# A change to a kernel

A Trainium2 kernel in raw Bass. Each change is traced through the code before it is run; then its result is given, and at the end why.

## The inputs

From the reference program:

~~~python
D_MODEL = 1024
BATCH = 1
SEQ = 512
DEPTH = 2
HEAD_DIM = 64
BLOCK = 128
A_HEADS = 8
A_KV = 2
WINDOW = 128
B_HEADS = 8
B_KV = 2
GRID_W = 64
C_WIDTH = 512
C_GROUPS = 4
C_GROUP_DIM = C_WIDTH // C_GROUPS
CHUNK = 128
N_BRANCH = 3
BRANCH_WIDTH = 512
ROPE_THETA = 10000.0
MEM_LEN = 256
X_HEADS = 4
X_HEAD_DIM = 128
X_WIDTH = X_HEADS * X_HEAD_DIM
D_FF = 2816
CONV_W = 3
ALPHA = (2 * DEPTH) ** 0.25
BETA = (8 * DEPTH) ** -0.25
LN_EPS = 1e-5
RMS_EPS = 1e-6
A_Q_W = A_HEADS * HEAD_DIM
A_KV_W = A_KV * HEAD_DIM
B_Q_W = B_HEADS * HEAD_DIM
B_KV_W = B_KV * HEAD_DIM
IN_SIZES = (A_Q_W, A_KV_W, A_KV_W, B_Q_W, B_KV_W, B_KV_W, 2 * C_WIDTH, N_BRANCH * D_MODEL)
D_IN = sum(IN_SIZES)
N_EVEN = (DEPTH + 1) // 2
N_ODD = DEPTH // 2
EPS = 1e-6
A_HEADS_2 = 4
A_WIDTH = D_MODEL // 2
HEAD_DIM_2 = A_WIDTH // A_HEADS_2
IDX_HEADS = 16
IDX_DIM = 64
TOPK_MAX = 256
Q_BLOCK = 128
ROPE_THETA_2 = 500000.0
POOL_WINDOWS = (2, 4, 8, 16)
B_WIDTH = D_MODEL - A_WIDTH
IN_AB = sum(AB_SIZES)
def setup_inputs(seed=0):
    out = dict(first_inputs(seed))
    for name, value in second_inputs(seed + 1).items():
        if name != "x":
            out[name + "_2"] = value
    return out
def setup_inputs(seed=0):
    import zlib
    import numpy as np
    out = dict(_drawn_inputs(seed))
    spreads = {}
    factors = {'b_gate': 3.674,
     'a_sink': 8.0,
     'b_q_gain': 8.0,
     'b_k_gain': 8.0,
     'c_ln_g': 7.98,
     'c_ln_b': 7.997,
     'c_bs': 8.0,
     'f_conv_b': 4.037,
     'norm_cross_2': 8.0,
     'norm_mem_2': 5.796,
     'a_q_norm_2': 8.0,
     'a_k_norm_2': 8.0,
     'conv_b_in_2': 5.536,
     'conv_dw_b_2': 3.269,
     'conv_ln_b_2': 6.31,
     'cross_q_norm_2': 8.0,
     'cross_k_norm_2': 8.0}
    for name, (base, spread) in spreads.items():
        noise = np.random.default_rng([zlib.crc32(name.encode()), seed]).standard_normal(out[name].shape)
        drawn = base * np.exp(spread * noise) if base else spread * noise
        out[name] = __import__('jax').numpy.asarray(drawn.astype(out[name].dtype))
    for name, factor in factors.items():
        out[name] = (out[name] * factor).astype(out[name].dtype)
    return out
~~~

## The kernel

This version passes the check below. Parts that the changes do not touch are left out, as marked.

~~~python
import numpy as np
import concourse.bass as bass
from concourse import mybir
from contextlib import ExitStack
F32 = mybir.dt.float32
F32R = mybir.dt.float32r
ALU = mybir.AluOpType
ACT = mybir.ActivationFunctionType
AX = mybir.AxisListType
S = 512
D = 1024
NT = 4
# ... lines 13 to 39 left out
NR = 5
LOOK = 4
HEAD = 4
# ... lines 43 to 57 left out
class Events:
    def __init__(self, known, handles):
        self.known, self.handles = known, handles
        self.at, self.n = {}, dict.fromkeys(SEMS, 0)
    def up(self, sem, *names, by=1):
        self.n[sem] += by
        for name in names:
            assert name not in self.at, name
            self.at[name] = (sem, self.n[sem])
        return self.handles[sem], by
# ... lines 68 to 74 left out
class Engine:
    def __init__(self, e):
        self.e, self.seen = e, {}
    def wait_ge(self, handle, value):
        if value and self.seen.get(str(handle), 0) < value:
            self.seen[str(handle)] = value
            if self.e is not DRY:
                self.e.wait_ge(handle, value)
# ... lines 83 to 89 left out
class Gemm:
    def __init__(self, si, kind, tag, nk, pieces, op, orient, nout, gain=None, per=None, width=S, base=0):
        self.si, self.kind, self.tag, self.nk, self.pieces, self.op = si, kind, tag, nk, tuple(pieces), op
        self.orient, self.nout, self.gain, self.width, self.base = orient, nout, gain, width, base
        self.cols = sum(p[3] - p[2] for p in self.pieces)
        self.per = per or max(1, 1024 // self.cols)
        self.nu = -(-nk // self.per)
        self.unit, self.grp = {}, []
    def ks(self, u):
        return range(u * self.per, min(self.nk, u * self.per + self.per))
# ... lines 100 to 111 stand in the diff
        return 2 * c, len(self.chunks[c])
    def slot_of(self, q, pair):
        return self.slot[q, 0 if pair in self.chunks[0] else 1]
class Att:
    def __init__(self, name, si, nh, dv, wide, keys, group=None):
        self.name, self.si, self.nh, self.dv, self.wide, self.keys = name, si, nh, dv, wide, keys
        self.per = 512 // dv
        group = group or nh
        self.items = [(t, c * group + q) for c in range(nh // group) for t in range(NT) for q in range(group)]
        self.no = {}
def drive(*gens):
    live = [[g, r] for g, r in gens]
    while live:
        for item in list(live):
            for _ in range(item[1]):
                try:
                    next(item[0])
                except StopIteration:
                    live.remove(item)
                    break
# ... lines 132 to 140 left out
def beside(main, *others):
    for _ in main:
        for g, r in others:
            for _ in range(r):
                next(g, None)
def chain(*fs):
# ... lines 147 to 154 stand in the diff
        self.free = [(i, None) for i in range(8)]
# ... lines 156 to 162 stand in the diff
    def add(self, *item):
        self.items.append(item)
    def take(self):
        b, before = self.free.pop(0)
        self.bank.append(b)
        self.prev.append(before)
        return len(self.bank) - 1
    def give(self, g):
        self.free.append((self.bank[g], g))
# ... lines 172 to 179 stand in the diff
        if self.hold:
            self.hold = False
            self.prefetch(len(self.units) - 1)
    def use(self, desc):
        self.units.append(desc)
        self.prefetch(len(self.units) - 1)
        return len(self.units) - 1
    def gemm(self, G, evac, head=False, tail=None, fine=False):
        G.grp = [self.take() for _ in range(G.nout)]
        outs = list(range(G.nout))
        steps, q = [], min(HEAD, G.nu)
# ... lines 191 to 194 left out
                    steps.append(("turn", tiles[-1]))
# ... lines 196 to 206 left out
        elif fine:
            half = G.nout // 2
            steps = [(u, outs[a:a + half], None) for u in range(G.nu) for a in (0, half)]
        else:
            steps = [(u, outs, None) for u in range(G.nu)]
# ... lines 212 to 215 left out
        for j, s in enumerate(steps):
# ... lines 217 to 226 left out
            u, os_, part = s
# ... lines 228 to 239 left out
    def ev(self, G):
        def evac(o):
# ... lines 242 to 245 left out
        for _ in range(n):
# ... lines 247 to 260 left out
            self.step_rest()
            yield
    def turn_upto(self, t):
# ... lines 264 to 272 stand in the diff
        self.leave(t)
        self.norm(si, t)
    def turn_x(self, si, t):
        for j in (0, 4):
            g = self.take()
            self.add("turn_x", si, t, j, g)
            self.give(g)
    def norm(self, si, t):
        if si <= 5:
            self.add("ln", si, t)
        if si >= 5:
            self.add("rms", si, t)
    def residual(self, si, name, idx, nk, op, norm=True, first=True, base=0):
        for hf in range(2):
            pieces = ((name, idx, hf * 512, hf * 512 + 512),)
# ... lines 288 to 291 left out
            if si == 11:
                for t in range(NT):
                    self.add("store", 0, t)
                def last(t):
                    self.add("ev", G, t)
                    self.give(G.grp[t])
# ... lines 298 to 304 stand in the diff
                elif t == 2:
                    self.turn_x(si, 0)
                    self.leave(2)
                else:
                    late = [("ln", si, 2), ("turn", si, 2), ("norm", si, 3)] if si in (2, 5) else \
                        [("ln", si, 2), ("norm", si, 3), ("turn", si, 2)]
                    self.rest = [("turn", si, 1)] + late + [("turn", si, 3)]
            yield from self.gemm(G, None, tail=tail)
# ... lines 313 to 380 stand in the diff
            for u in range(halves[0].nu):
                for G in halves:
                    ks = G.ks(u)
# ... lines 384 to 399 left out
        self.rest = [("turn", si, 1), ("norm", si, 2), ("norm", si, 3), ("turn", si, 2), ("turn", si, 3)]
    def attend(self, A, put, hold=False):
        n = len(A.items)
        grp, later, no = {}, [], 0
# ... lines 404 to 428 left out
        self.held = [f for _, f in later]
# ... lines 430 to 456 left out
        si = 3 * l
# ... lines 458 to 546 left out
        for _ in range(len(AA.items)):
            for steps in (first, normed, pb):
                next(steps, None)
        for _ in range(6):
# ... lines 551 to 553 left out
        for n, _ in enumerate(second):
# ... lines 555 to 564 left out
    def cross1(self, l):
        si = 3 * l + CROSS
        self.add("gb_loads", si)
        G = Gemm(si, "xk", l, 8, (("x_wkv", l, 0, 512),), "mem", "F", 4, width=256)
        self.step_rest()
        for _ in self.gemm(G, self.ev(G)):
            self.step_rest()
        G = Gemm(si, "xv", l, 8, (("x_wkv", l, 512, 1024),), "mem", "T", 2)
        for _ in self.gemm(G, self.ev(G)):
            self.step_rest()
        G = Gemm(si, "xq", l, 8, (("x_wq", l, 0, 512),), "x", "F", 4)
        drive((self.gemm(G, self.ev(G)), 1))
        A = Att(("X", l), si, 4, 128, 256, lambda t: (0, 2))
        drive((self.attend(A, self.put(A), True), 1))
        self.by_tiles(si, "x_wo", l, 4, "att")
    def ffn(self, si, l):
# ... lines 581 to 587 stand in the diff
                G = Gemm(si, "up1", (l, m), 8, pieces, "x", "F", 4)
            else:
# ... lines 590 to 616 stand in the diff
        n_iq, n_ik, n_q, n_u = [0, 0], [0], [0, 0], [0]
        scored, turned, pro, picked = set(), set(), set(), {0}
        def part(kind, tag, c0, c1, orient="T", nout=4, head=False, count=None):
            G = Gemm(si, kind, tag, 8, (("w_in_ab_2", 0, c0, c1),), "x", orient, nout, gain=gain,
                     per=8 if nout == 1 else None)
            ev = self.ev(G)
            def evac(o):
                ev(o)
                if count is not None:
                    count[0 if len(count) == 1 else tag] += 1
            return self.gemm(G, evac, head=head)
# ... lines 628 to 720 left out
        products = chain(lambda: part("ik", 0, 3072, 3152, "F", 1, count=n_ik),
                         lambda: part("iq", 1, 2560, 3072, count=n_iq), project)
        side = chain(keys, lambda: queries(0), lambda: scores(0), lambda: queries(1), lambda: scores(1), turns)
        chooser, pool = choose(), pools()
        for _ in products:
# ... lines 726 to 740 left out
        for n, _ in enumerate(self.residual(si, name, idx, 8, op)):
# ... lines 742 to 747 left out
        si = CONVMOD
# ... lines 749 to 853 left out
        for evac in later:
# ... lines 855 to 857 left out
        si = 6 + 3 * l + CROSS
        name, op, n, gain = (("cross_wk_2", "mem", 2, "n_mem") if j < 2 else ("cross_wq_2", "x", 4, "n_cross"))
        G = Gemm(si, "craw", (l, j), 8, ((name, l, j % 2 * 512, j % 2 * 512 + 512),), op, "T", n, gain=(gain, l * 8))
        ev = self.ev(G)
# ... lines 862 to 866 left out
        si = 6 + 3 * l + CROSS
# ... lines 868 to 909 left out
        self.ins, self.out = ins, out
        self.parked = nc.dram_tensor("park", (S, D), F32, kind="Internal").ap()
        sb = lambda n, s, d=F32: ctx.enter_context(nc.sbuf_tensor(n, s, d))
        self.x = sb("x", [128, NT, D])
        self.xh, self.xl = sb("xh", [128, 8, S], F32R), sb("xl", [128, 8, S], F32R)
# ... lines 915 to 919 left out
        self.st = sb("st", [128, 320])
# ... lines 921 to 955 left out
        self.wd = u(4096, 6144).rearrange("p (q b c) -> p q b c", q=3, b=4)
        self.zx = [u(10368 + 768 * q, 768) for q in range(2)]
        self.hh, self.hl = (a[:, :, :].rearrange("p k s -> p (k s)") for a in (self.ah, self.al))
# ... lines 959 to 961 left out
        self.sc = t4(u(6656, 2048))
# ... lines 963 to 1012 left out
    def z(self, si, pair):
        return self.u(pair % 2 * 2048 if si < 6 else pair % 3 * 1024, 1024)
    def hid(self, side, pair, b, n):
        a = pair % 3 * 1792 + b * 256
        return side[:, a:a + n]
# ... lines 1018 to 1062 left out
def tensor_program(m, sc, ev, pe):
# ... lines 1064 to 1070 left out
    def mm(G, u, outs, part, fin):
# ... lines 1072 to 1077 left out
        for o in outs:
# ... lines 1079 to 1082 left out
            tiles = [o] if G.orient == "T" else range(c0 // 128, c1 // 128)
            for kk, k in enumerate(G.ks(u)):
                xh, xl, kb = m.xh, m.xl, k
                if G.op == "x":
                    if G.si == 0:
                        pe.wait_ge(*ev["xt", k])
                    else:
                        for t in tiles:
                            pe.wait_ge(*ev["xs", G.si, t, k // 4 * 4])
                elif G.op == "mg":
                    pe.wait_ge(*ev["merged", G.si, k])
                elif G.op == "mem":
                    pe.wait_ge(*ev["mem", G.si])
# ... lines 1096 to 1102 stand in the diff
                            pe.wait_ge(*ev["os", (("A", "B")[G.base // 4], G.si // 3), 0, t])
                    elif G.op == "att":
                        pe.wait_ge(*ev["os", ("X", G.si // 3), 0, o])
# ... lines 1106 to 1124 left out
                    opened.add(g)
            names = [("grp", g)] if end else []
            if o == outs[-1] and fin:
# ... lines 1128 to 1137 stand in the diff
                begin(g)
            if q in AFTER:
                pe.wait_ge(*ev["sev", F.si, F.ph, AFTER[q], tt])
            for kk, pair in enumerate(F.chunks[c]):
                pe.wait_ge(*ev["hid", F.si, pair])
                a = slice(tt * 128, tt * 128 + 128)
                hh, hl = (m.hid(side, pair, LEFT[q], 256)[:, a] for side in (m.hh, m.hl))
                wh, wl = (side[:, j % NR, kk * 512:kk * 512 + 512] for side in (m.wh, m.wl))
                whole = c == len(F.chunks) - 1 and kk == len(F.chunks[c]) - 1
                for n, (lw, rw) in enumerate(((hh, wh), (hh, wl), (hl, wh))):
# ... lines 1148 to 1154 stand in the diff
    def turn_x(si, t, j, g):
        ps = begin(g)
        pe.wait_ge(*ev["d_cst"])
        src = m.slot(si, t) if si >= 6 else m.x[:, t, :]
        pe.wait_ge(*ev["xn" if si >= 6 else "ln", si, t])
        for q in range(4):
            i = pe.e.transpose(ps[:, tile(q)], src[:, tile(j + q)], ident)
        i.then_inc(*ev.up("pe_at", ("grp", g), ("turned", si, t, j)))
    def qk_turn(l, br, t, part, g):
# ... lines 1164 to 1174 left out
        i.then_inc(*ev.up("pe_at", ("grp", g), ("qk_turned", l, br, t, part)))
    def qk(A, i, g):
# ... lines 1177 to 1181 left out
        if name in "AB":
# ... lines 1183 to 1186 left out
            pairs = [(both, k[name][:, h // 4, k0 * 128:k1 * 128]) for k in (m.khigh, m.klow)]
        elif name == "X":
            pe.wait_ge(*ev["xk", l, h])
            pe.wait_ge(*ev["xq", l, h])
            pairs = [(m.xqT[:, h, tile(t)], m.xkT[:, h, :])]
        elif name == "M":
# ... lines 1193 to 1195 left out
            pairs = [(m.mqT[0][:, h, tile(t)], m.mqT[1][:, h, 0:w])]
        else:
# ... lines 1198 to 1200 left out
            pairs = [(m.cqT[:, 2 * h + q, tile(t)], m.ckT[:, 2 * h + q, :]) for q in range(2)]
        for q, (lw, rw) in enumerate(pairs):
            ins = pe.e.matmul(ps[:, 0:w], lw, rw, start=q == 0, stop=q == len(pairs) - 1)
# ... lines 1204 to 1345 left out
    def c_turn(l, j, t, g):
# ... lines 1347 to 1351 left out
        i.then_inc(*ev.up("pe_at", ("grp", g), ("c_turned", l, j, t)))
    does = dict(mm=mm, smm=smm, turn_x=turn_x, qk_turn=qk_turn, qk=qk, pt=pt, pv=pv, oput=oput, chunk=chunk, iq_turn=iq_turn,
# ... lines 1354 to 1358 left out
def scalar_program(m, sc, ev, act):
    bk = m.bk
    def psum(g):
        act.wait_ge(*ev["grp", g])
# ... lines 1363 to 1365 left out
    def xt(q):
        act.wait_ge(*ev["d_xt", q])
        act.e.activation(m.xh[:, q, :], m.u(q * 512, 512), ACT.Copy).then_inc(*ev.up("x_hi", ("xt_hi", q)))
    def split_seven(j):
        _, F, q, c = sc.units[j]
        act.wait_ge(*ev["used", j - NR])
        for pair in F.chunks[c]:
            act.wait_ge(*ev[(COMBO[q], F.si, pair) if q in COMBO else ("d_sw", F.si, pair)])
        n = F.at(c)[1]
# ... lines 1375 to 1380 stand in the diff
            .then_inc(*ev.up("x_hi", ("hid_hi", si, pair)))
    def split(j):
        if j not in sc.raw:
            return split_seven(j)
        k0, nk, pieces, gain = sc.units[j]
# ... lines 1386 to 1388 left out
        if j >= NR:
            act.wait_ge(*ev["used", j - NR])
# ... lines 1391 to 1399 left out
    def turn_x(si, t, j, g):
        ps = psum(g)
        act.e.activation(m.xh[:, j:j + 4, tile(t)], four(ps), ACT.Copy).then_inc(*ev.up("x_hi", ("xs_hi", si, t, j)))
    def rms(si, t):
        ss, rs = m.st[:, 240 + t:241 + t], m.st[:, 244 + t:245 + t]
        if si == 5:
            act.wait_ge(*ev["ln", si, t])
# ... lines 1407 to 1418 left out
    def merged(l, ch):
# ... lines 1420 to 1423 left out
    def mem_load(si):
# ... lines 1425 to 1504 left out
        elif G.kind in ("u", "v"):
# ... lines 1506 to 1522 left out
        elif G.kind in ("xk", "xv", "xq") and o % 2:
# ... lines 1524 to 1557 left out
        elif G.kind in ("mv", "mu"):
# ... lines 1559 to 1669 left out
    does = dict(xt=xt, split=split, hid_hi=hid_hi, turn_x=turn_x, rms=rms, merged=merged, mem_load=mem_load, mem2_split=mem2_split,
                head_norm=head_norm, qk_turn=qk_turn, qk=qk, pt=pt, on=on, oput=oput, chunk=chunk, ev=evac,
# ... lines 1672 to 1677 left out
def vector_program(m, sc, ev, dve):
    bk = m.bk
    def psum(g):
        dve.wait_ge(*ev["grp", g])
# ... lines 1682 to 1684 left out
    def heads(a, n):
        return a.rearrange("p (h d) -> p h d", h=n)
    def own():
        dve.wait_ge(*ev.now("dve_ev"))
    def xt(q):
        dve.wait_ge(*ev["xt_hi", q])
        dve.e.tensor_tensor(m.xl[:, q, :], m.u(q * 512, 512), m.xh[:, q, :].bitcast(F32), ALU.subtract) \
            .then_inc(*ev.up("x_lo", ("xt", q)))
    def split_seven(j):
        _, F, q, c = sc.units[j]
        n = F.at(c)[1]
        part = lambda a: a[:, j % NR, 0:n * 512].rearrange("p (k c) -> p k c", k=n)
# ... lines 1697 to 1706 stand in the diff
        w = m.wd[:, F.pairs.index(pair)]
        dst, x, y = {"T1": (1, 1, 0), "T2": (1, 3, 1), "T3": (0, 1, 0), "T4": (2, 2, 1)}[name]
        if name == "T1":
            dve.wait_ge(*ev["d_sw", F.si, pair])
        else:
            dve.wait_ge(*ev["w_lo", F.slot_of({"T2": 5, "T3": 1, "T4": 2}[name], pair)])
            dve.wait_ge(*ev["T1" if name == "T2" else "T2", F.si, pair])
        dve.e.tensor_tensor(w[:, dst, :], w[:, x, :], w[:, y, :], ALU.subtract) \
            .then_inc(*ev.up("dve_ev", (name, F.si, pair)))
    def sev(F, q, tt):
        ps = bk[sc.bank[F.home[HOME[q]][tt]]]
        dve.wait_ge(*ev["grp7", F.si, F.ph, q, tt])
        names = [("sev", F.si, F.ph, q, tt)]
        if q in (2, 3, 7, 4):
            names.append(("free", F.home[HOME[q]][tt]))
# ... lines 1722 to 1738 stand in the diff
        k0, nk, pieces, gain = sc.units[j]
        cols = sum(p[3] - p[2] for p in pieces)
        s, r = j % NR, sc.raw[j] % NRAW
# ... lines 1742 to 1753 left out
    def turn_x(si, t, j, g):
        ps = bk[sc.bank[g]]
        dve.wait_ge(*ev["xs_hi", si, t, j])
        dve.e.tensor_tensor(m.xl[:, j:j + 4, tile(t)], four(ps), m.xh[:, j:j + 4, tile(t)].bitcast(F32), ALU.subtract) \
            .then_inc(*ev.up("x_lo", ("free", g), ("xs", si + 1, t, j)))
    def ln(si, t):
# ... lines 1760 to 1767 stand in the diff
        dve.wait_ge(*ev["d_gb", si, 0])
        dve.e.scalar_tensor_tensor(x, x, mv[:, 0:1], m.gb[:, 0, :], ALU.subtract, ALU.mult).then_inc(*ev.up("dve_ev"))
# ... lines 1770 to 1772 left out
        dve.e.scalar_tensor_tensor(x, x, rs, m.gb[:, 1, :], ALU.mult, ALU.add) \
            .then_inc(*ev.up("dve_ev", ("ln", si, t)))
    def merged(l, ch):
        dve.wait_ge(*ev["merged_hi", 3 * l, ch])
        dve.e.scalar_tensor_tensor(m.xl[:, ch, :], m.mg[:, ch, :], m.c("pw")[:, 15:16], m.xh[:, ch, :].bitcast(F32),
                                   ALU.mult, ALU.subtract).then_inc(*ev.up("x_lo", ("merged", 3 * l, ch)))
    def mem_split(si):
        dve.wait_ge(*ev["mem_hi", si])
        dve.e.tensor_tensor(m.meml, m.mraw(si).rearrange("p (k s) -> p k s", k=8), m.memh.bitcast(F32), ALU.subtract) \
            .then_inc(*ev.up("x_lo", ("mem", si)))
# ... lines 1783 to 1785 left out
    def head_norm(l, t):
# ... lines 1787 to 1789 left out
    def head_scale(l, t):
# ... lines 1791 to 1794 left out
    def rope(l, br, t):
        x1, x2, d1, _, tmp, cos, sin = rope_views(m, br, t)
# ... lines 1797 to 1804 left out
        dve.e.tensor_tensor(tmp[1], x2, sin, ALU.mult).then_inc(*ev.up("dve_ev"))
# ... lines 1806 to 1808 left out
        dve.e.tensor_tensor(d1, tmp[0], tmp[1], ALU.subtract).then_inc(*ev.up("dve_ev", ("rope_v", l, br, t)))
# ... lines 1810 to 1846 left out
            dve.e.tensor_scalar(nm, nm, -1.0, None, ALU.mult).then_inc(*ev.up("dve_ev", ("nm", A.name, i)))
            return
        dve.e.tensor_reduce(nm, ps[:, 0:w], AX.X, ALU.max).then_inc(*ev.up("dve_ev"))
# ... lines 1850 to 1855 left out
        dve.e.tensor_scalar(nm, nm, -scale, None, ALU.mult).then_inc(*ev.up("dve_ev", ("nm", A.name, i)))
# ... lines 1857 to 1863 left out
        dve.e.tensor_copy(dst, ps[:, 0:dst.shape[-1]]).then_inc(*ev.up("dve_ev", ("pT", A.name, i), ("free", g)))
# ... lines 1865 to 1869 left out
            dve.e.tensor_tensor(m.e8, m.sink, nm, ALU.add).then_inc(*ev.up("dve_ev", ("sink_add", A.name, no)))
            dve.wait_ge(*ev["exp", A.name, j])
            dve.wait_ge(*ev["sink_exp", A.name, no])
            dve.e.tensor_tensor(sm, sm, m.e8, ALU.add).then_inc(*ev.up("dve_ev"))
# ... lines 1874 to 1890 left out
        st, mv, rs = (m.st[:, 64 + t * 16 + a:64 + t * 16 + b] for a, b in ((0, 6), (6, 8), (8, 9)))
# ... lines 1892 to 1898 left out
        dve.e.scalar_tensor_tensor(x, x, mv[:, 0:1], m.lg, ALU.subtract, ALU.mult).then_inc(*ev.up("dve_ev"))
# ... lines 1900 to 1902 left out
        dve.e.scalar_tensor_tensor(x, x, rs, m.lb, ALU.mult, ALU.add).then_inc(*ev.up("dve_ev", ("chunk_ln", l, t)))
# ... lines 1904 to 1913 left out
        dve.e.tensor_tensor(mt, mt, m.uT[:, c, :], ALU.mult).then_inc(*ev.up("dve_ev", ("chunk_m", l, c)))
# ... lines 1915 to 1932 left out
                dve.e.tensor_tensor(xs, xs, ps[:, :], ALU.add).then_inc(*ev.up("dve_ev", done, name))
# ... lines 1934 to 1938 left out
            dve.e.tensor_copy(m.qk3[br][:, o, 0:512], psum(g)[:, :]).then_inc(*ev.up("dve_ev", done, ("qk", l, br, o)))
# ... lines 1940 to 1943 left out
            dve.e.tensor_copy(m.v3[br][:, o, :], ps[:, 128:256]).then_inc(*ev.up("dve_ev", done, ("kv", l, br, o)))
# ... lines 1945 to 1961 left out
        elif G.kind in ("xk", "xv", "xq") and o % 2 == 0:
            dst = {"xk": m.xkT, "xv": m.xvm, "xq": m.xqT}[G.kind][:, o, :]
            dve.e.tensor_copy(dst, psum(g)[:, 0:dst.shape[-1]]).then_inc(*ev.up("dve_ev", done, (G.kind, G.tag, o)))
# ... lines 1965 to 1988 left out
            dve.e.tensor_tensor(b, b, ps[:, :], ALU.mult).then_inc(*ev.up("dve_ev", done, ("prod", G.si, f)))
# ... lines 1990 to 1994 left out
                dve.e.tensor_scalar(th, th, 0.5, 0.5, ALU.mult, ALU.add).then_inc(*ev.up("dve_ev", ("th_half", f)))
# ... lines 1996 to 2006 left out
                dve.e.tensor_tensor(m.cgain[1], m.cgain[1], m.cgain[0], ALU.mult).then_inc(*ev.up("dve_ev"))
# ... lines 2008 to 2033 left out
        dve.e.tensor_tensor(q[3], x1, sin, ALU.mult).then_inc(*ev.up("dve_ev"))
        own()
        dve.e.tensor_tensor(x1, q[0], q[1], ALU.subtract)
        dve.e.tensor_tensor(x2, q[2], q[3], ALU.add).then_inc(*ev.up("dve_ev", *names))
# ... lines 2038 to 2050 left out
        dve.e.tensor_tensor(m.ik, ps[:, :, 16:80], rs(64), ALU.mult).then_inc(*ev.up("dve_ev", ("free", g)))
# ... lines 2052 to 2059 left out
        dve.e.tensor_tensor(q[3], x1, sin, ALU.mult).then_inc(*ev.up("dve_ev"))
        own()
        dve.e.tensor_tensor(x1, q[0], q[1], ALU.subtract)
        dve.e.tensor_tensor(x2, q[2], q[3], ALU.add).then_inc(*ev.up("dve_ev"))
# ... lines 2064 to 2072 left out
            dve.e.tensor_scalar(s, r, wv, None, ALU.mult).then_inc(*ev.up("dve_ev", ("acc", n), ("sum", t, h)))
# ... lines 2074 to 2091 left out
        dve.e.tensor_scalar(s, s, -2.0e38, BIG, ALU.is_gt, ALU.mult).then_inc(*ev.up("dve_ev", ("picked", t)))
# ... lines 2093 to 2155 left out
    def conv_out(ch):
        dve.wait_ge(*ev["conv_out_hi", ch])
        dve.e.tensor_tensor(m.al[:, ch, :], m.y[:, ch, :], m.ah[:, ch, :].bitcast(F32), ALU.subtract) \
            .then_inc(*ev.up("x_lo", ("conv_out", ch)))
    def c_norm(l, j, t):
# ... lines 2161 to 2163 left out
        dve.e.tensor_tensor(raw, raw, m.crms(j, t).unsqueeze(2).broadcast_to([128, 2, 256]), ALU.mult) \
            .then_inc(*ev.up("dve_ev", ("c_norm", l, j, t)))
    def c_turn(l, j, t, g):
# ... lines 2167 to 2173 stand in the diff
                conv_start=conv_start, conv0=conv0, conv=conv,
                conv_pe_split=conv_pe_split, conv_join=conv_join, conv_w=conv_w, conv_mu=conv_mu, conv_norm=conv_norm, conv_var=conv_var,
                conv_col=conv_col, conv_rs=conv_rs, conv_out=conv_out, c_norm=c_norm, c_turn=c_turn)
# ... lines 2177 to 2179 left out
def gpsimd_program(m, sc, ev, pool):
    def own():
        pool.wait_ge(*ev.now("pool_ev"))
    def heads(a, n):
        return a.rearrange("p (h d) -> p h d", h=n)
    def rstd(out, var, scale, eps, *names):
        pool.wait_ge(*ev["d_cst"])
        pool.e.tensor_scalar(out, var, scale, eps, ALU.mult, ALU.add).then_inc(*ev.up("pool_ev"))
        own()
        pool.e.tensor_tensor(out, out, m.c("pw")[:, 0:out.shape[-1]], ALU.pow).then_inc(*ev.up("pool_ev", *names))
    def ln(si, t):
# ... lines 2191 to 2209 stand in the diff
    def head_norm(l, t):
        ss = m.st[:, 64 + t * 10:64 + t * 10 + 10]
        pool.wait_ge(*ev["hn_red", l, t])
        rstd(ss, ss, 1.0 / 64, RMS_EPS, ("hn_rs", l, t))
    def head_scale(l, t):
# ... lines 2215 to 2221 left out
        i.then_inc(*ev.up("pool_ev", ("hn_gain", l, t)))
    def rope(l, br, t):
        x1, x2, _, d2, tmp, cos, sin = rope_views(m, br, t)
# ... lines 2225 to 2230 left out
        pool.e.tensor_tensor(tmp[3], x1, sin, ALU.mult).then_inc(*ev.up("pool_ev"))
# ... lines 2232 to 2234 left out
        pool.e.tensor_tensor(d2, tmp[2], tmp[3], ALU.add).then_inc(*ev.up("pool_ev", ("rope_g", l, br, t)))
# ... lines 2236 to 2243 left out
    def chunk_ln(l, t):
# ... lines 2245 to 2247 left out
    def evac(G, o):
# ... lines 2249 to 2260 left out
        pool.e.tensor_tensor(m.mg[:, ch, :], m.mg[:, ch, :], m.tms[((n - 1) * 8 + ch) % 2], ALU.add) \
            .then_inc(*ev.up("pool_ev", ("mg", l, n, ch)))
    def mem2_split(si):
# ... lines 2264 to 2272 left out
    def mq_scale(which, t):
# ... lines 2274 to 2276 left out
        pool.e.tensor_tensor(v, v, m.mgain[which].unsqueeze(1).broadcast_to([128, 4, 128]), ALU.mult) \
            .then_inc(*ev.up("pool_ev", ("mq_gain", which, t)))
    def conv_col(g):
# ... lines 2280 to 2286 stand in the diff
            does[kind](*args)
def sync_program(m, sc, ev, sp):
    ins = m.ins
    def weights(r):
        if r < len(sc.raws):
            _, nk, pieces, _ = sc.units[sc.raws[r]]
            n = nk * sum(p[3] - p[2] for p in pieces)
            sp.e.dma_start(m.wr[:, r % NRAW, 0:n], ins["wpk"][r, :, 0:n]) \
# ... lines 2295 to 2305 stand in the diff
            sp.e.dma_start(m.u(q * 512, 512), ins["xT"][:, q * 512:q * 512 + 512]) \
                .then_inc(*ev.up(f"d_xt{q}", ("d_xt", q), by=16))
            if q < NRAW:
                weights(q)
        sp.e.dma_start(m.cst[:, :], ins["cst"]).then_inc(*ev.up("d_cst", "d_cst", by=16))
        sp.e.dma_start(m.par[:, :], ins["par"]).then_inc(*ev.up("d_par", "d_par", by=16))
    def split(j):
# ... lines 2313 to 2323 left out
    def park(l):
        if l:
            for t in range(NT):
                sp.wait_ge(*ev["ln", 3 * l - 1, t])
                sp.e.dma_start(m.parked[tile(t), :], m.x[:, t, :]).then_inc(*ev.up(f"d_park{t}", ("d_park", l, t), by=16))
    def gb_rows(si):
        l, n = si // 3, si % 3 + 1
        sp.e.dma_start(m.gb[:, 0, :], row(f"ln{n}_g", l, D)).then_inc(*ev.up("d_gb0", ("d_gb", si, 0), by=16))
        sp.e.dma_start(m.gb[:, 1, :], row(f"ln{n}_b", l, D)).then_inc(*ev.up("d_gb1", ("d_gb", si, 1), by=16))
# ... lines 2333 to 2344 left out
    def mem_load(si):
# ... lines 2346 to 2381 left out
    def finish():
        for t in range(NT):
            sp.wait_ge(*ev["d_park", 1, t])
            for hf in range(2):
                sp.wait_ge(*ev["d_out", hf, t])
        sp.e.nop()
# ... lines 2388 to 2455 left out
def lay_out(inputs, plan):
# ... lines 2457 to 2491 left out
    for j, (k0, nk, pieces, _) in enumerate(plan):
        at = 0
        width = sum(p[3] - p[2] for p in pieces)
        dst = pk[j, :, 0:nk * width].reshape(128, nk, width)
# ... lines 2496 to 2516 stand in the diff
           for k, v in arrays.items()}
    out = nc.dram_tensor("out_0", (S, D), _mybir.dt.float32, kind="ExternalOutput").ap()
    emit(nc, ins, out, sc)
    r = _run(nc, [{"in_" + k: v for k, v in arrays.items()}], core_ids=[0])
    return r.results[0]["out_0"].reshape(1, S, D)
~~~

## The check

Each version is built for the chip and then run in the instruction-level simulator with its race detector on. The run must end, and the outputs must be finite and agree with the reference within bounds. A version can fail by a data race, a semaphore race, a deadlock, NaN or inf, wrong values, a read of memory that it has not written, or a refusal by the build. The simulator fills memory that was never written with NaN and refuses most reads of bytes that still belong to an earlier tile.

## Change 1, to the kernel above

~~~diff
--- before.py
+++ after.py
@@ -100,12 +100,13 @@
 LEFT = {1: 0, 5: 4, 2: 2, 6: 5, 3: 6, 7: 1, 4: 3}
 RIGHT = {1: 0, 5: 1, 2: 2, 6: 1, 3: 3, 7: 0, 4: 2}
 COMBO = {5: "T1", 6: "T2", 7: "T3", 4: "T4"}
+ORDER = (1, 2, 5, 6, 3, 7, 4)
 HOME = {1: "a", 6: "a", 7: "a", 5: "b", 3: "b", 2: "c", 4: "d"}
 PART = {1: ((0, 0),), 5: ((1, 1),), 2: ((0, 0),), 6: ((0, 1),), 3: ((0, 1),), 7: ((1, 1), (1, 0)), 4: ((1, 0),)}
 AFTER = {6: 1, 7: 6, 3: 5}
 class Seven:
-    def __init__(self, si, ph, pairs, final):
-        self.si, self.ph, self.pairs, self.final = si, ph, tuple(pairs), final
+    def __init__(self, si, ph, pairs):
+        self.si, self.ph, self.pairs = si, ph, tuple(pairs)
         self.chunks = [self.pairs[:2]] + ([self.pairs[2:]] if len(pairs) > 2 else [])
         self.slot, self.home = {}, {}
     def at(self, c):
@@ -147,8 +148,8 @@
     for f in fs:
         yield from f()
 class Script:
-    def __init__(self, total):
-        self.total = total
+    def __init__(self, plan):
+        self.plan = plan
         self.items, self.units, self.bank, self.prev = [], [], [], []
         self.hold = False
         self.got = {(l, j): 0 for l in range(2) for j in range(4)}
@@ -156,7 +157,7 @@
         self.split = self.rel = 0
         self.rest, self.held = [], []
         self.last_gate, self.last_branch, self.conv_g = {}, {}, None
-        self.soon, self.part = [], None
+        self.soon = []
         self.build()
         self.raws = [j for j, d in enumerate(self.units) if d[0] != "seven"]
         self.raw = {j: r for r, j in enumerate(self.raws)}
@@ -172,8 +173,12 @@
     def prefetch(self, i):
         if self.hold:
             return
-        n = len(self.units) if self.total is None else self.total
-        while self.split < min(i + 1 + LOOK, self.rel + NR, n):
+        units = self.plan or self.units
+        while self.split < min(i + 1 + LOOK, self.rel + NR, len(units)):
+            if units[self.split][0] == "seven":
+                _, F, q, c = units[self.split]
+                for pair in F.chunks[c] if q in COMBO else ():
+                    self.add("combo", F, COMBO[q], pair)
             self.add("split", self.split)
             self.split += 1
     def resume(self):
@@ -264,9 +269,6 @@
         while any(kind == "turn" and tt <= t for kind, _, tt in self.rest):
             self.step_rest()
     def leave(self, t):
-        if self.part is not None:
-            self.out_of(self.part, 4, t - 2)
-            return
         self.add("ev", self.last_res, t)
         self.give(self.last_res.grp[t])
     def close(self, si, t):
@@ -298,7 +300,7 @@
                     self.add("store", 1, t)
                 yield from self.gemm(G, None, tail=last)
                 continue
-            self.last_res, self.part = G, None
+            self.last_res = G
             def tail(t):
                 if t < 2:
                     self.close(si, t)
@@ -313,68 +315,73 @@
     def tick(self):
         if self.soon:
             self.add(*self.soon.pop(0))
-    def out_of(self, F, q, tt):
-        self.add("sev", F, q, tt)
-        if q in (2, 3, 7, 4):
-            self.give(F.home[HOME[q]][tt])
     def seven(self, F):
         n = len(F.chunks)
-        order = [(q, c) for c in range(n) for q in (1, 5, 2)] + [(q, c) for q in (6, 3, 7) for c in range(n)]
-        combos = {(1, 0): (("T2", 0), ("T3", 0)), (5, 0): (("T4", 0),), (2, 0): (("T2", 1), ("T3", 1)),
-                  (1, 1): (("T4", 1),)} if n > 1 else {}
-        def product(q, c, tiles, fin):
+        for q in ORDER:
             if HOME[q] not in F.home:
                 F.home[HOME[q]] = [self.take(), self.take()]
-            if (q, c) not in F.slot:
+            for c in range(n):
                 F.slot[q, c] = self.use(("seven", F, q, c))
-            self.add("smm", F, q, c, tiles, fin)
-            if fin:
+                self.add("smm", F, q, c)
                 self.rel += 1
                 self.prefetch(F.slot[q, c])
-        for q, c in order:
-            product(q, c, (0, 1), True)
-            for name, cc in combos.get((q, c), ()):
-                for pair in F.chunks[cc] if cc < n else ():
-                    self.add("combo", F, name, pair)
-            if c == n - 1:
-                for tt in range(2):
-                    self.out_of(F, q, tt)
-                    if F.final and q == 3:
-                        if F.si == 11:
-                            self.add("store", 0, tt)
-                            self.add("store", 1, tt)
-                        else:
-                            self.norm(F.si, tt)
-                    if F.final and F.si == 11 and q == 7:
-                        self.add("store", 1, tt + 2)
-            self.tick()
+                if c < n - 1:
+                    yield
+            for tt in range(2):
+                self.add("sev", F, q, tt)
+                if q in (2, 3, 7, 4):
+                    self.give(F.home[HOME[q]][tt])
             yield
-        if not F.final:
-            for c in range(n):
-                product(4, c, (0, 1), True)
-                yield
-            for tt in range(2):
-                self.out_of(F, 4, tt)
-            return
-        self.part = F
-        for tt in range(2):
-            for c in range(n):
-                product(4, c, (tt,), tt == 1)
-            if F.si == 11:
-                self.out_of(F, 4, tt)
-                self.add("store", 0, tt + 2)
-            elif tt == 0:
-                self.turn_x(F.si, 0)
+    def last_pairs(self, si, name, l):
+        halves = [Gemm(si, "res", (hf, False, True), 4, ((name, (l, 18), hf * 512, hf * 512 + 512),), "hid", "T", 4,
+                       base=18) for hf in range(2)]
+        self.last_res = halves[1]
+        def part(t, u):
+            for G in halves:
+                if u == 0:
+                    G.grp.append(self.take())
+                    if t == 0:
+                        G.unit[0] = self.use((0, 2, G.pieces, None))
+                elif t == 0:
+                    G.unit[1] = self.use((2, 2, G.pieces, None))
+                self.add("mm", G, u, [t], None, t == NT - 1)
+                if t == NT - 1:
+                    self.rel += 1
+                    self.prefetch(G.unit[u])
+        def finish(t):
+            if si == 11:
+                for hf, G in enumerate(halves):
+                    self.add("ev", G, t)
+                    self.give(G.grp[t])
+                    self.add("store", hf, t)
+                return
+            self.add("ev", halves[0], t)
+            self.give(halves[0].grp[t])
+            if t < 2:
+                self.close(si, t)
+            elif t == 2:
+                self.turn_x(si, 0)
                 self.leave(2)
+        for t in range(2):
+            part(t, 0)
+        yield
+        for t in range(2):
+            part(t, 1)
+            finish(t)
             yield
-        if F.si != 11:
-            late = [("ln", F.si, 2), ("turn", F.si, 2), ("norm", F.si, 3)] if F.si in (2, 5) else \
-                [("ln", F.si, 2), ("norm", F.si, 3), ("turn", F.si, 2)]
-            self.rest = [("turn", F.si, 1)] + late + [("turn", F.si, 3)]
+        for t in range(2, NT):
+            for u in range(2):
+                part(t, u)
+            finish(t)
+            yield
+        if si != 11:
+            late = [("ln", si, 2), ("turn", si, 2), ("norm", si, 3)] if si in (2, 5) else \
+                [("ln", si, 2), ("norm", si, 3), ("turn", si, 2)]
+            self.rest = [("turn", si, 1)] + late + [("turn", si, 3)]
     def by_tiles(self, si, name, idx, nk, op):
         halves = [Gemm(si, "res", (hf, True, True), nk, ((name, idx, hf * 512, hf * 512 + 512),), op, "T", 4)
                   for hf in range(2)]
-        self.last_res, self.part = halves[1], None
+        self.last_res = halves[1]
         for t in range(NT):
             for G in halves:
                 G.grp.append(self.take())
@@ -581,7 +588,7 @@
         one = si < 6
         if one:
             self.add("gb_loads", si)
-        up = "f_w_up" if one else None
+        up, down = ("f_w_up", "f_w_down") if one else (None, "ffn_w_down_2")
         def ups(m):
             if one:
                 pieces = ((up, l, m * 128, m * 128 + 256), (up, l, (m + FT) * 128, (m + FT) * 128 + 256))
@@ -590,27 +597,50 @@
                 pieces = (("ffn_w_gate_2", l, m * 128, m * 128 + 256), ("ffn_w_up_2", l, m * 128, m * 128 + 256))
                 G = Gemm(si, "up2", (l, m), 8, pieces, "x", "F", 4, gain=("n_ffn", l * 8))
             return self.gemm(G, self.ev(G), head=m == 0)
-        before = None
-        for ph, (made, pairs) in enumerate((((0, 1, 2), (0, 1)), ((3, 4), (2, 3, 4)), ((5, 6, 7), (5, 6, 7)),
-                                            ((8, 9, 10), (8, 9, 10)))):
-            F = Seven(si, ph, pairs, ph == 3)
-            loads = {0: ((1, 0), (1, 2)), 1: ((0, 0), (0, 1), (0, 2))}.get(ph, ((0, 1), (0, 3), (1, 1)))
-            diffs = {0: ((1, 3), (2, 0)), 1: ((0, 2), (0, 3), (1, 0))}.get(ph, ((0, 3), (1, 1), (1, 3)))
-            early = {(2, 1): "T2", (2, 2): "T3", (2, 3): "T4"} if ph == 0 else {}
-            for n, pair in enumerate(made):
-                for step, _ in enumerate(ups(2 * pair)):
-                    if (n, step) in loads:
-                        self.add("down_load", F, before, pairs[loads.index((n, step))], l)
-                    if (n, step) in diffs:
-                        self.add("combo", F, "T1", pairs[diffs.index((n, step))])
-                    if (n, step) in early:
-                        for one_of in pairs:
-                            self.add("combo", F, early[n, step], one_of)
-                    self.tick()
+        def made(pair, seven=None, per=(0, 0, 0, 0), after=0, loads=None):
+            for step, _ in enumerate(ups(2 * pair)):
+                if loads is not None and step in (1, 2, 3):
+                    self.add("down_load", *loads, 3 * loads[0].ph + step - 1, l)
+                if seven is None:
+                    if self.soon:
+                        self.add(*self.soon.pop(0))
+                elif step < 2 and self.soon:
+                    self.add(*self.soon.pop(0))
+                for _ in range(per[step] if seven else 0):
+                    next(seven, None)
+            if pair < 9:
                 self.add("comb", si, pair)
-                self.soon += [("hid_hi", si, pair), ("hid_lo", si, pair)]
-            drive((self.seven(F), 1))
-            before = F
+            self.soon += [("hid_hi", si, pair), ("hid_lo", si, pair)]
+        F = [Seven(si, ph, range(3 * ph, 3 * ph + 3)) for ph in range(3)]
+        made(0)
+        made(1, loads=(F[0], None))
+        made(2)
+        for ph in range(3):
+            products = self.seven(F[ph])
+            pair = 3 * ph + 3
+            made(pair, products, (2, 2, 2, 2))
+            if ph < 2:
+                made(pair + 1, products, (2, 2, 2, 0))
+                drive((products, 1))
+                made(pair + 2, loads=(F[ph + 1], F[ph]))
+            else:
+                held, self.soon = self.soon, []
+                steps = ups(2 * pair + 2)
+                for step in range(4):
+                    next(steps)
+                    if step < 2:
+                        for _ in range(3):
+                            next(products, None)
+                    if step == 1:
+                        drive((products, 1))
+                        self.soon = held
+                    elif self.soon:
+                        self.add(*self.soon.pop(0))
+                drive((steps, 1))
+                self.soon += [("hid_hi", si, 10), ("hid_lo", si, 10)]
+        while self.soon:
+            self.add(*self.soon.pop(0))
+        drive((self.last_pairs(si, down, l), 1))
     def mixer2(self):
         si = MIXER2
         gain = ("n_mix", 0)
@@ -1096,7 +1126,11 @@
                     xh, xl = m.memh, m.meml
                 else:
                     xh, xl, kb = m.ah, m.al, G.base + k
-                    if G.op == "branch" and G.base == 8:
+                    if G.op == "hid":
+                        pe.wait_ge(*ev["hid", G.si, kb // 2])
+                        xh, xl = (m.hid(side, kb // 2, 2 * (kb % 2), 512).unsqueeze(1) for side in (m.hh, m.hl))
+                        kb = 0
+                    elif G.op == "branch" and G.base == 8:
                         pe.wait_ge(*ev["chunk", G.si, k])
                     elif G.op == "branch":
                         for t in tiles:
@@ -1128,10 +1162,10 @@
                 names.append(("used", j))
             if names:
                 i.then_inc(*ev.up("mm", *names))
-    def smm(F, q, c, tiles, fin):
+    def smm(F, q, c):
         j = F.slot[q, c]
         pe.wait_ge(*ev["w_lo", j])
-        for tt in tiles:
+        for tt in range(2):
             g = F.home[HOME[q]][tt]
             ps = bk[sc.bank[g]]
             if g not in opened:
@@ -1148,7 +1182,7 @@
                     i = pe.e.matmul(ps[:, :], lw, rw, start=g not in opened, stop=whole and n == 2, skip_group_check=True)
                     opened.add(g)
             names = [("grp7", F.si, F.ph, q, tt)] if whole else []
-            if tt == tiles[-1] and fin:
+            if tt:
                 names.append(("used", j))
             if names:
                 i.then_inc(*ev.up("mm", *names))
@@ -1375,6 +1409,14 @@
         act.e.activation(m.wh[:, j % NR, 0:n * 512].rearrange("p (k c) -> p k c", k=n), m.right(F, q, c), ACT.Copy) \
             .then_inc(*ev.up("w_hi", ("w_hi", j, 0)))
     def hid_hi(si, pair):
+        if pair >= 3:
+            act.wait_ge(*ev["grp7", si, pair // 3 - 1, 4, 1])
+        if pair >= 9:
+            for p in range(2):
+                act.wait_ge(*ev["prod", si, 2 * pair + p])
+            act.e.activation(m.hid(m.hh, pair, 0, 1024), m.z(si, pair), ACT.Copy) \
+                .then_inc(*ev.up("x_hi", ("hid_hi", si, pair)))
+            return
         act.wait_ge(*ev["comb", si, pair])
         act.e.activation(m.hid(m.hh, pair, 0, 1024), m.z(si, pair), ACT.Copy)
         act.e.activation(m.hid(m.hh, pair, 4, 768), m.zx[pair % 2], ACT.Copy) \
@@ -1697,10 +1739,26 @@
         dve.wait_ge(*ev["w_hi", j, 0])
         dve.e.tensor_tensor(part(m.wl), m.right(F, q, c), part(m.wh).bitcast(F32), ALU.subtract) \
             .then_inc(*ev.up("w_lo", ("w_lo", j)))
+    def comb(si, pair):
+        z, zx = heads(m.z(si, pair), 4), heads(m.zx[pair % 2], 3)
+        for p in range(2):
+            dve.wait_ge(*ev["prod", si, 2 * pair + p])
+        if pair >= 2:
+            dve.wait_ge(*ev["hid", si, pair - 2])
+        dve.e.tensor_tensor(zx[:, 0, :], z[:, 1, :], z[:, 3, :], ALU.add).then_inc(*ev.up("dve_ev"))
+        own()
+        dve.e.tensor_tensor(zx[:, 1, :], zx[:, 0, :], z[:, 0, :], ALU.subtract).then_inc(*ev.up("dve_ev"))
+        dve.e.tensor_tensor(z[:, 1, :], z[:, 0, :], z[:, 1, :], ALU.subtract).then_inc(*ev.up("dve_ev"))
+        own()
+        dve.e.tensor_tensor(zx[:, 2, :], z[:, 2, :], zx[:, 1, :], ALU.subtract) \
+            .then_inc(*ev.up("dve_ev", ("comb", si, pair)))
     def hid_lo(si, pair):
         dve.wait_ge(*ev["hid_hi", si, pair])
-        dve.e.tensor_tensor(m.hid(m.hl, pair, 0, 1024), m.z(si, pair), m.hid(m.hh, pair, 0, 1024).bitcast(F32),
-                            ALU.subtract)
+        i = dve.e.tensor_tensor(m.hid(m.hl, pair, 0, 1024), m.z(si, pair), m.hid(m.hh, pair, 0, 1024).bitcast(F32),
+                                ALU.subtract)
+        if pair >= 9:
+            i.then_inc(*ev.up("x_lo", ("hid", si, pair)))
+            return
         dve.e.tensor_tensor(m.hid(m.hl, pair, 4, 768), m.zx[pair % 2], m.hid(m.hh, pair, 4, 768).bitcast(F32),
                             ALU.subtract).then_inc(*ev.up("x_lo", ("hid", si, pair)))
     def combo(F, name, pair):
@@ -1722,17 +1780,13 @@
         for n, (half, hf) in enumerate(PART[q]):
             t = 2 * half + tt
             xs = m.x[:, t, hf * 512:hf * 512 + 512]
-            whole = F.final and (q in (2, 3, 4) or (q, hf) == (7, 1))
-            marks = ([("res", F.si, hf, t)] if whole else []) + (names if n == len(PART[q]) - 1 else [])
+            marks = names if n == len(PART[q]) - 1 else []
             own()
             if F.si < 6 and F.ph == 0 and (q in (1, 5, 6) or (q, hf) == (7, 0)):
                 i = dve.e.scalar_tensor_tensor(xs, xs, ALPHA, ps[:, :], ALU.mult, ALU.add)
             else:
                 i = dve.e.tensor_tensor(xs, xs, ps[:, :], ALU.add)
             i.then_inc(*ev.up("dve_ev", *marks))
-            if F.final and F.si < 6 and (q, hf) in ((2, 0), (7, 1)):
-                own()
-                dve.e.bn_stats(m.st[:, t * 16 + hf * 6:t * 16 + hf * 6 + 6], xs).then_inc(*ev.up("dve_ev"))
     def split(j):
         if j not in sc.raw:
             return split_seven(j)
@@ -1760,8 +1814,7 @@
         x, st = m.x[:, t, :], m.st[:, t * 16:t * 16 + 12]
         mv, rs = m.st[:, t * 16 + 12:t * 16 + 14], m.st[:, t * 16 + 14:t * 16 + 15]
         own()
-        hf = 0 if si in (2, 5) and t >= 2 else 1
-        dve.e.bn_stats(st[:, hf * 6:hf * 6 + 6], x[:, hf * 512:hf * 512 + 512]).then_inc(*ev.up("dve_ev"))
+        dve.e.bn_stats(st[:, 6:12], x[:, 512:1024]).then_inc(*ev.up("dve_ev"))
         own()
         dve.e.bn_aggr(mv, st).then_inc(*ev.up("dve_ev", ("ln_mv", si, t)))
         own()
@@ -2167,7 +2220,7 @@
         if t % 2 == 0:
             dst = (m.ckT if j < 2 else m.cqT)[:, (j % 2) * 4:(j % 2) * 4 + 4, tile(t)]
             dve.e.tensor_copy(dst, four(psum(g))).then_inc(*ev.up("dve_ev", ("free", g), ("cT", l, j, t)))
-    does = dict(xt=xt, split=split, hid_lo=hid_lo, combo=combo, sev=sev, turn_x=turn_x, ln=ln, merged=merged, mem_load=mem_split, mem2_low=mem_split,
+    does = dict(xt=xt, split=split, comb=comb, hid_lo=hid_lo, combo=combo, sev=sev, turn_x=turn_x, ln=ln, merged=merged, mem_load=mem_split, mem2_low=mem_split,
                 gate_bias=gate_bias, head_norm=head_norm, head_scale=head_scale, rope=rope, qk_turn=qk_turn, qk=qk, pt=pt, on=on, oput=oput,
                 chunk_ln=chunk_ln, chunk=chunk, ev=evac, iq_rope=iq_rope, iq_turn=iq_turn, ik_back=ik_back,
                 score=score, causal=causal, pick=pick, picked=picked, mq_rope=mq_rope, pool_mm=pool_mm,
@@ -2191,19 +2244,6 @@
         a = t * 16
         pool.wait_ge(*ev["ln_mv", si, t])
         rstd(m.st[:, a + 14:a + 15], m.st[:, a + 13:a + 14], 1.0, LN_EPS, ("ln_rs", si, t))
-    def comb(si, pair):
-        z, zx = heads(m.z(si, pair), 4), heads(m.zx[pair % 2], 3)
-        for p in range(2):
-            pool.wait_ge(*ev["prod", si, 2 * pair + p])
-        if pair >= 2:
-            pool.wait_ge(*ev["hid", si, pair - 2])
-        pool.e.tensor_tensor(zx[:, 0, :], z[:, 1, :], z[:, 3, :], ALU.add).then_inc(*ev.up("pool_ev"))
-        own()
-        pool.e.tensor_tensor(zx[:, 1, :], zx[:, 0, :], z[:, 0, :], ALU.subtract).then_inc(*ev.up("pool_ev"))
-        pool.e.tensor_tensor(z[:, 1, :], z[:, 0, :], z[:, 1, :], ALU.subtract).then_inc(*ev.up("pool_ev"))
-        own()
-        pool.e.tensor_tensor(zx[:, 2, :], z[:, 2, :], zx[:, 1, :], ALU.subtract) \
-            .then_inc(*ev.up("pool_ev", ("comb", si, pair)))
     def rms(si, t):
         pool.wait_ge(*ev["ss", si, t])
         rstd(m.st[:, 244 + t:245 + t], m.st[:, 240 + t:241 + t], 1.0 / D, RMS_EPS, ("rs", si, t))
@@ -2280,7 +2320,7 @@
         pool.wait_ge(*ev["conv_cols"])
         pool.e.tensor_tensor(m.ctot[:, 0:4], m.ctot[:, 0:4], m.c("pw")[:, 0:4], ALU.pow) \
             .then_inc(*ev.up("pool_ev", "conv_root"))
-    does = dict(comb=comb, ln=ln, rms=rms, head_norm=head_norm, head_scale=head_scale, rope=rope, chunk_ln=chunk_ln, ev=evac, mem2_split=mem2_split,
+    does = dict(ln=ln, rms=rms, head_norm=head_norm, head_scale=head_scale, rope=rope, chunk_ln=chunk_ln, ev=evac, mem2_split=mem2_split,
                 mq_norm=mq_norm, mq_scale=mq_scale, conv_col=conv_col)
     for kind, *args in sc.items:
         if kind in does:
@@ -2295,11 +2335,11 @@
                 .then_inc(*ev.up(f"d_w{r % NRAW}", ("d_w", sc.raws[r]), by=16))
     def down_load(F, before, pair, l):
         n = F.pairs.index(pair)
-        if before is None or n >= len(before.pairs):
+        if before is None:
             sp.wait_ge(*ev["act", F.si, 0])
         else:
             sp.wait_ge(*ev["w_lo", before.slot_of(4, before.pairs[n])])
-        sp.e.dma_start(m.wd[:, n].rearrange("p b c -> p (b c)"), ins["wdn"][(F.si // 6 * 2 + l) * 11 + pair, :, :]) \
+        sp.e.dma_start(m.wd[:, n].rearrange("p b c -> p (b c)"), ins["wdn"][(F.si // 6 * 2 + l) * 9 + pair, :, :]) \
             .then_inc(*ev.up(f"d_sw{n}", ("d_sw", F.si, pair), by=16))
     def start():
         for q in range(8):
@@ -2496,21 +2536,24 @@
         for name, idx, c0, c1 in pieces:
             w, r0 = g[name], 0
             if isinstance(idx, tuple):
-                w = w[idx[0]][idx[1]]
+                if "down" in name:
+                    w, r0 = w[idx[0]], idx[1] * 128
+                else:
+                    w = w[idx[0]][idx[1]]
             else:
                 w = w[idx]
             r = r0 + k0 * 128
             dst[:, :, at:at + c1 - c0] = w[r:r + nk * 128, c0:c1].reshape(nk, 128, c1 - c0).transpose(1, 0, 2)
             at += c1 - c0
     a["wpk"] = pk
-    a["wdn"] = np.concatenate([np.asarray(g[n]).reshape(22, 2, 128, 1024).transpose(0, 2, 1, 3).reshape(22, 128, 2048)
-                               for n in ("f_w_down", "ffn_w_down_2")])
+    a["wdn"] = np.concatenate([np.asarray(g[n]).reshape(2, 11, 2, 128, 1024)[:, 0:9].transpose(0, 1, 3, 2, 4)
+                               .reshape(18, 128, 2048) for n in ("f_w_down", "ffn_w_down_2")])
     return a
 def kernel(**inputs):
     import concourse.bacc as _bacc
     from concourse import mybir as _mybir
     from concourse.bass_utils import run_bass_kernel_spmd as _run
-    sc = Script(len(Script(None).units))
+    sc = Script(Script(None).units)
     arrays = lay_out(inputs, [sc.units[j] for j in sc.raws])
     nc = _bacc.Bacc("TRN2", target_bir_lowering=False, num_devices=1, dynamic_dma_scratch_size=1024)
     ins = {k: nc.dram_tensor("in_" + k, v.shape, _mybir.dt.float32, kind="ExternalInput").ap()
~~~

### Trace

1. Hunks in order.
- Constants: `ORDER` is new; `Seven` loses `final`.
- `Script`: takes a `plan` of units; `part` goes.
- `prefetch`: adds `combo` items before a seven unit's `split`.
- `leave`, `residual`: the `part` path goes.
- `seven`: one loop over `ORDER`, both row tiles per `smm`, with `tick()` gone. `last_pairs` is new.
- `ffn`: `made` interleaves up products with the generator `seven`; three phases of three pairs; the last two pairs go to `last_pairs`.
- PE: operand kind `"hid"`; `smm` loses two arguments.
- `hid_hi`: new waits on `grp7`, and a short form for pairs 9 and 10. `hid_lo`: a short form too.
- `comb`: moves from the Pool queue to the Vector queue. `sev`, `ln`: `sev` loses its statistics, and `ln` always computes the second half's.
- `down_load`, `lay_out`, `wdn`: 9 pairs per layer instead of 11.

2. `comb` on VectorE. It reads z[1] and z[3] to form zx[0], calls `own()`, then writes z[1]; the write follows a wait on the earlier increment. zx[1] is waited on by the second `own()` before zx[2] reads it. The Trainium skill's VectorE page says that the drain between operations does not make a same-engine read-after-write safe; the two `own()` calls supply the semaphore. `hid_hi` waits on `comb`, which is the last increment. The rotation of zx is covered by `ev["hid", si, pair - 2]`. Closed.

3. `wdn` indexing: (F.si // 6 * 2 + l) * 9 + pair with pair ≤ 8 reaches at most 3 * 9 + 8 = 35, and two arrays of 18 rows give 36. In `lay_out`, a tuple idx on a "down" name gives r0 = 18 * 128 and k0 of 0 or 2, so rows 2304 to 2815 of 2816. Inside the array.

4. PSUM banks during the interleave. `made(3)` opens an up Gemm with 4 banks. q=1 takes two ("a"), q=2 takes two ("c"): 8 in all. q=2 gives its pair back; q=5 takes two ("b"): 8 again; q=6 reuses "a". In `made(4)` the next Gemm holds 4, with a and b making 8; q=3 returns b, q=7 returns a, q=4 takes "d". The list never needs a ninth, provided that the up banks return at the Gemm's end (those lines are left out).

5. Size of the interleave. Up Gemm: cols = 512, per = 1024 // 512 = 2, nk = 8, so nu = 4 units and 4 steps, matching the four-entry `per`. `seven(F)`: 7 values of q and n = 2 chunks, with a yield after c=0 and one after the `sev` items; 14 yields, one `smm` each. Call them S1 to S14: S1, S2 are q=1; S13, S14 are q=4.

6. First trip of the interleave, pair 2's split. After `made(2)`, `soon` is [hid_hi 2, hid_lo 2]: `made(1)` and `made(2)` drained pairs 0 and 1. In `made(3, products, (2, 2, 2, 2))`, step 0 runs `elif step < 2 and self.soon: self.add(*self.soon.pop(0))` once, adding hid_hi 2. Then two `next` calls add S1, S2 and `sev` for q=1, tt=0 and 1. Only step 1 adds hid_lo 2.

7. Does VectorE reach hid_lo 2? S2 is chunk 1, pair 2, and PE runs `pe.wait_ge(*ev["hid", F.si, pair])` with pair = 2. That name is raised only in `hid_lo`, on VectorE. `sev` starts with `dve.wait_ge(*ev["grp7", F.si, F.ph, q, tt])`, and that name is raised by S2's matmul (`whole` is true at c = 1). On the Vector queue the `sev` items precede hid_lo 2. So VectorE waits for S2, S2 waits for hid_lo 2, and hid_lo 2 stands behind the waiting `sev`. A cycle, unless the left-out lines of `gemm` also pop `soon`; the printed removals took the `tick()` calls out of `seven` and `ffn`.

8. Second place, independent of that. After `made(3)`, `soon` holds hid_hi 3 and hid_lo 3. `made(4, products, (2, 2, 2, 0))` pops hid_hi 3 at step 0, before the next two `next` calls; eight of the 14 products are in the script by then. `hid_hi(3)` runs `act.wait_ge(*ev["grp7", si, pair // 3 - 1, 4, 1])`, which is phase 0, q=4, tt=1, raised by S14.

9. Has ScalarE already issued the split that S14 needs? `prefetch` stops at min(i + 1 + LOOK, rel + NR, len), with LOOK 4, so only four units past the current one are split. With the unit of `made(4)` step 0 as current, the units after it are S9, S10, the next up unit, S11. The splits of S12, S13 and S14 come after hid_hi 3 among the items. S14 runs `pe.wait_ge(*ev["w_lo", j])`; w_lo needs `w_hi`, which ScalarE raises in `split_seven`, behind its blocked `hid_hi(3)`. ScalarE waits for S14 and S14 waits for ScalarE.

10. Could the wait in step 8 be satisfied by something earlier? `up` asserts that each name is unique, and ("grp7", si, 0, 4, 1) is raised once, so no earlier increment stands for it. A pop of `soon` in unseen lines of `gemm` would only move hid_hi 3 earlier. The last phase sets `held, self.soon = self.soon, []` until the products are done, so pair 9's split does come after them; phases 0 and 1 have no such holding.

11. Remaining places. `hid_hi` for pairs 9 and 10 waits on `prod` in place of `comb`; `ffn` adds no `comb` for them, which agrees. PE's `"hid"` operand takes blocks 2 * (kb % 2) of width 512 in pairs 9 and 10, written by the 1024-wide copies. `last_pairs` reads tile t from it through kb = 0 after `unsqueeze(1)`. `ln` computes only the second half's statistics, as the first half's come from the residual evacuation (left out).

12. Weighing. The data movement checks out. Two ordering cycles show: VectorE at `sev` ahead of `hid_lo 2`, and ScalarE at `hid_hi 3` ahead of the splits for S12 to S14. Both rest on fixed program order within one queue, so no timing avoids them, and the first sits in the first feed-forward block. The forecast is a hang there, before any output is written.

Verdict before the run: it deadlocks (chance of passing: 5 in 100).

### Result

The version deadlocked.

~~~text
DeadlockException: Deadlock detected!
simulate(): machine quiescent with 48 timeline(s) still parked — deadlock:
  core 0 I-19347: parked on SemWait { wait: SyncWait { sync_type: semaphore, id: 100, ant_name: Some("mm"), wait_mode: sem_ge_imm, wait_value: Some(181), wait_reg: None }, receive_overhead_ns: 11 }
  core 0 I-26081: parked on SemWait { wait: SyncWait { sync_type: semaphore, id: 100, ant_name: Some("mm"), wait_mode: sem_ge_imm, wait_value: Some(182), wait_reg: None }, receive_overhead_ns: 4 }
  core 0 I-30153: parked on SemWait { wait: SyncWait { sync_type: semaphore, id: 107, ant_name: Some("dve_ev"), wait_mode: sem_ge_imm, wait_value: Some(609), wait_reg: None }, receive_overhead_ns: 35 }
  core 0 I-30861: parked on SemWait { wait: SyncWait { sync_type: semaphore, id: 105, ant_name: Some("w_lo"), wait_mode: sem_ge_imm, wait_value: Some(106), wait_reg: None }, receive_overhead_ns: 0 }
[cut]
~~~

## Trying a fix

Step 7, with step 9 queued behind it: `mm` 181 fits `sev` on `grp7`, 182 the next split on `used`; `dve_ev` 609 and `w_lo` 106 are likely Pool and SP starved. PE's line is cut. Tight `down_load` steps are mended too.

~~~diff
--- before.py
+++ after.py
@@ -600,11 +600,12 @@
         def made(pair, seven=None, per=(0, 0, 0, 0), after=0, loads=None):
             for step, _ in enumerate(ups(2 * pair)):
-                if loads is not None and step in (1, 2, 3):
-                    self.add("down_load", *loads, 3 * loads[0].ph + step - 1, l)
+                if loads is not None and step < 3:
+                    self.add("down_load", *loads, 3 * loads[0].ph + step, l)
                 if seven is None:
                     if self.soon:
                         self.add(*self.soon.pop(0))
-                elif step < 2 and self.soon:
-                    self.add(*self.soon.pop(0))
+                elif pair % 3 == 0:
+                    while self.soon:
+                        self.add(*self.soon.pop(0))
                 for _ in range(per[step] if seven else 0):
                     next(seven, None)
~~~

Pairs 2, 5 and 8 now get both `hid` items before their first product; pairs 3 and 6 keep theirs until S14 is written, and the four waiting items fit the next pair's four steps. Loading one step sooner puts the third `down_load` ahead of a later unit's split, on which SP likely waits. The banks are unchanged. The left-out evacuation lines and the new tail remain the risk. Chance of passing: 77 in 100.

The patched version passed the check.

The run confirms that the changed order ends with right values; the patched version was not run on a chip. The patch cures both cycles by issue order, dropping no wait. It gives up issuing pair 3's and 6's `hid` items between later products; their `grp7` wait barred writing before S14 anyway. The `down_load` hunk rests on left-out SP lines, was not tested alone and is not proven needed.

## Why change 1 failed

The deciding rule is the code's: items reach each queue in script order, and a wait ahead of what satisfies it never ends. The Trainium skill's hang page lists unsatisfiable semaphore waits as a cause of hangs and its PSUM page makes VectorE strict FIFO, so a chip would likely hang too (not run).

Before the change, `self.tick()` after each chunk 0 product put the last pair's `hid` items ahead of chunk 1, and `hid_hi` had no `grp7` wait.

The trace in hindsight. The forecast was right, and step 7 decided it. Recounted, the 14 yields of step 5, the eight products of step 8 and the four units ahead in step 9 hold.

Steps 4, 7 and 11 lean on left-out lines of `gemm` and the evacuation. A hang alone would not settle step 7's reservation, as the second cycle hangs too; the two consecutive `mm` counts fit the first, so nothing unseen seems to have popped `hid_lo 2` in time. The second fault, steps 8 to 10, lies later in the script, behind the first; the patched version does not have it, since pairs 4 and 7 no longer pop `soon`.

To carry over. When products are interleaved with the making of their inputs, list each queue's items in script order. Check that the operand's last producing item precedes any item on its queue that waits for the product, and that on no queue does a wait for a late product precede a split which that product needs.
